# A change to a kernel

A Trainium2 kernel in Tile. Each change is traced through the code before it is run; then its result is given, and at the end why.

## The inputs

From the reference program:

~~~python
D_MODEL = 2048
BATCH = 1
SEQ = 512
DEPTH = 1
MIX_WIDTH = D_MODEL
MLA_WIDTH = D_MODEL // 2
HGRN_WIDTH = MIX_WIDTH - MLA_WIDTH
MLA_HEADS = 8
MLA_V_DIM = MLA_WIDTH // MLA_HEADS
MLA_NOPE_DIM = 128
MLA_ROPE_DIM = 64
MLA_Q_RANK = D_MODEL // 4
MLA_KV_RANK = D_MODEL // 8
ROPE_BASE = 10000.0
Q_BLOCK = 128
HGRN_HEADS = 8
HGRN_KEY_DIM = 128
HGRN_VAL_DIM = HGRN_WIDTH // HGRN_HEADS
HGRN_QK_WIDTH = HGRN_HEADS * HGRN_KEY_DIM
HGRN_CHUNK = 64
D_FF = 4 * D_MODEL
NORM_EPS = 1e-6
N_MOD = 6
IN_WIDTH = MLA_Q_RANK + MLA_KV_RANK + MLA_ROPE_DIM + 3 * HGRN_QK_WIDTH + 2 * HGRN_WIDTH
kernel_name = "hymba_mla_hgrn2_adaln_encoder_layer"
_drawn_inputs = setup_inputs
def setup_inputs(seed: int = 0) -> dict:
    key = jax.random.key(seed)
    ks = jax.random.split(key, 24)
    f32 = jnp.float32
    def nrm(k, shape, fan_in, s=1.0):
        return jax.random.normal(k, shape, f32) * (s * fan_in ** -0.5)
    def gain(k, shape):
        return 1.0 + 0.05 * jax.random.normal(k, shape, f32)
    offs = jax.random.randint(ks[2], (BATCH, 1), 0, 1024, dtype=jnp.int32)
    positions = (jnp.arange(SEQ, dtype=jnp.int32)[None, :] + offs).astype(jnp.int32)
    return {
        "x": jax.random.normal(ks[0], (BATCH, SEQ, D_MODEL), f32),
        "c": jax.random.normal(ks[1], (BATCH, D_MODEL), f32),
        "positions": positions,
        "w_mod": nrm(ks[3], (DEPTH, D_MODEL, N_MOD * D_MODEL), D_MODEL, 0.5),
        "b_mod": 0.01 * jax.random.normal(ks[4], (DEPTH, N_MOD * D_MODEL), f32),
        "pre_mix_g": gain(ks[5], (DEPTH, D_MODEL)),
        "post_mix_g": gain(ks[6], (DEPTH, D_MODEL)),
        "pre_mlp_g": gain(ks[7], (DEPTH, D_MODEL)),
        "post_mlp_g": gain(ks[8], (DEPTH, D_MODEL)),
        "w_in": nrm(ks[9], (DEPTH, D_MODEL, IN_WIDTH), D_MODEL),
        "q_norm_g": gain(ks[10], (DEPTH, MLA_Q_RANK)),
        "kv_norm_g": gain(ks[11], (DEPTH, MLA_KV_RANK)),
        "w_uq": nrm(ks[12], (DEPTH, MLA_Q_RANK, MLA_HEADS * (MLA_NOPE_DIM + MLA_ROPE_DIM)), MLA_Q_RANK),
        "w_ukv": nrm(ks[13], (DEPTH, MLA_KV_RANK, MLA_HEADS * (MLA_NOPE_DIM + MLA_V_DIM)), MLA_KV_RANK),
        "hgrn_norm_g": gain(ks[14], (DEPTH, HGRN_VAL_DIM)),
        "hgrn_lb_logits_fwd": 0.1 * jax.random.normal(ks[15], (DEPTH + 1, HGRN_QK_WIDTH), f32),
        "hgrn_lb_logits_bwd": 0.1 * jax.random.normal(ks[16], (DEPTH + 1, HGRN_QK_WIDTH), f32),
        "w_out": nrm(ks[17], (DEPTH, MIX_WIDTH, D_MODEL), MIX_WIDTH),
        "w_up": nrm(ks[18], (DEPTH, D_MODEL, D_FF), D_MODEL),
        "w_down": nrm(ks[19], (DEPTH, D_FF, D_MODEL), D_FF),
    }
def setup_inputs(seed=0):
    import zlib
    import numpy as np
    out = dict(_drawn_inputs(seed))
    spreads = {}
    factors = {'b_mod': 3.315,
     'post_mix_g': 3.703,
     'pre_mlp_g': 3.606,
     'post_mlp_g': 3.915,
     'q_norm_g': 8.0,
     'kv_norm_g': 8.0,
     'hgrn_norm_g': 17.537,
     'hgrn_lb_logits_fwd': 3.898,
     'hgrn_lb_logits_bwd': 4.306}
    for name, (base, spread) in spreads.items():
        noise = np.random.default_rng([zlib.crc32(name.encode()), seed]).standard_normal(out[name].shape)
        drawn = base * np.exp(spread * noise) if base else spread * noise
        out[name] = __import__('jax').numpy.asarray(drawn.astype(out[name].dtype))
    for name, factor in factors.items():
        out[name] = (out[name] * factor).astype(out[name].dtype)
    return out
~~~

## The kernel

This version passes the check below. Parts that the changes do not touch are left out, as marked.

~~~python
from contextlib import ExitStack
import numpy as np
import concourse.bass as bass
import concourse.tile as tile
from concourse import mybir
from concourse.masks import make_identity
from concourse._compat import with_exitstack
F32 = mybir.dt.float32
F32R = mybir.dt.float32r
I32 = mybir.dt.int32
U8 = mybir.dt.uint8
AF = mybir.ActivationFunctionType
ALU = mybir.AluOpType
AX = mybir.AxisListType
PSUM = bass.MemoryType.PSUM
DRAM = bass.MemoryType.DRAM
P = 128
S = 512
NT = S // P
D = 2048
KD = D // P
FF = 8192
HEADS = 8
EPS = 1e-6
O_Q, O_KV, O_HQ, O_FF, O_FB, O_HI, O_HG = 0, 512, 832, 1856, 2880, 3904, 4928
SM_SCALE = 192.0 ** -0.5
LEVELS = [1, 2, 4, 8, 16, 32, 64]
MAGIC = 12582912.0
PRI = 35
def _pieces(value, n):
    out, rest = [], np.float64(value)
    for _ in range(n):
        p = np.array([rest], np.float32)
        p.view(np.uint32)[:] &= np.uint32(0xFFFFF000)
        out.append(float(p[0]))
        rest = rest - np.float64(p[0])
    return out
@with_exitstack
def encoder_layer(ctx: ExitStack, tc: tile.TileContext, a, out):
    nc = tc.nc
    def pool(name, bufs=1, **kw):
        return tc.tile_pool(name=name, bufs=bufs, reuse_waits="tile", **kw)
    def ap(t, off, dims):
        return bass.AP(t.tensor, t.offset + off, [list(t.ap[0])] + [list(d) for d in dims])
    const = ctx.enter_context(pool("const"))
    stream = ctx.enter_context(pool("stream", 3))
    small = ctx.enter_context(pool("small", 2))
    banks = {}
    def psum(n_mm, n_sd):
        if banks:
            banks["ctx"].close()
        banks["ctx"] = ExitStack()
        banks["mm"] = banks["ctx"].enter_context(pool("mm", n_mm, space=PSUM))
        banks["sd"] = banks["ctx"].enter_context(pool("sd", n_sd, space=PSUM))
    psum(2, 2)
    ctx.callback(lambda: banks["ctx"].close())
    dram = ctx.enter_context(pool("dram", space=DRAM))
    x_d = a["x"][0]
    w_mod, w_in, w_uq, w_ukv = a["w_mod"][0], a["w_in"][0], a["w_uq"][0], a["w_ukv"][0]
    w_out, w_up, w_down = a["w_out"][0], a["w_up"][0], a["w_down"][0]
    x2_d = dram.tile([S, D], F32, name="x2_d")
    def mmt(name):
        return banks["mm"].tile([P, 512], F32, tag="mm", name=name)
    def sdt(name):
        return banks["sd"].tile([P, 512], F32, tag="sd", name=name)
    ident = const.tile([P, P], F32, name="ident")
    make_identity(nc, ident)
    ones = const.tile([P, P], F32, name="ones")
    nc.vector.memset(ones, 1.0)
    eps = const.tile([P, 1], F32, name="eps")
    nc.vector.memset(eps, EPS)
    cols = const.tile([P, 96], F32, name="cols")
    cols2 = const.tile([P, 38], F32, name="cols2")
    cond = const.tile([P, KD], F32, name="cond")
    lbA = const.tile([P, 16], F32, name="lbA")
    lbN = const.tile([P, 16], F32, name="lbN")
    lbB = const.tile([P, 16], F32, name="lbB")
    hgb = const.tile([P, P], F32, name="hgb")
    cosT = const.tile([P, NT, 64], F32, name="cosT")
    sinT = const.tile([P, NT, 64], F32, name="sinT")
    hs = const.tile([P, KD], F32, name="hs")
    hb = const.tile([P, KD], F32, name="hb")
    hs2 = const.tile([P, KD], F32, name="hs2")
    hb2 = const.tile([P, KD], F32, name="hb2")
    def rows(v, lo, hi):
        return v[0, lo * P:hi * P].rearrange("(r p) -> r p", p=P)
    with pool("setup") as sp:
        stc = sp.tile([16, P], F32, name="stc")
        st1 = sp.tile([96, P], F32, name="st1")
        st2 = sp.tile([38, P], F32, name="st2")
        with tc.high_priority(offset=40000):
            nc.scalar.dma_start(stc, rows(a["c"], 0, 16))
            nc.scalar.dma_start(st1[0:16, :], rows(a["pre_mix_g"], 0, 16))
            nc.scalar.dma_start(st1[16:32, :], rows(a["pre_mlp_g"], 0, 16))
            nc.scalar.dma_start(st1[32:64, :], rows(a["b_mod"], 0, 32))
            nc.scalar.dma_start(st1[64:96, :], rows(a["b_mod"], 48, 80))
            nc.scalar.dma_start(st2[0:4, :], rows(a["q_norm_g"], 0, 4))
            nc.scalar.dma_start(st2[4:6, :], rows(a["kv_norm_g"], 0, 2))
            nc.scalar.dma_start(st2[6:22, :], a["hgrn_lb_logits_fwd"].rearrange("l (h p) -> (l h) p", p=P))
            nc.scalar.dma_start(st2[22:38, :], a["hgrn_lb_logits_bwd"].rearrange("l (h p) -> (l h) p", p=P))
            nc.scalar.dma_start(hgb, a["hgrn_norm_g"][0:1, :].partition_broadcast(P)[:, 0, :])
        ps = sdt("ps_c")
        nc.tensor.transpose(ps[:, :16], stc, ident[:16, :16])
        th = sp.tile([P, KD], F32, name="cth")
        nc.scalar.activation(th, ps[:, :16], AF.Tanh, scale=0.5)
        nc.vector.scalar_tensor_tensor(cond, th, 1.0, ps[:, :16], ALU.add, ALU.mult)
        nc.vector.tensor_scalar(cond, cond, 0.5, None, ALU.mult)
        ps = sdt("ps_st1")
        nc.tensor.transpose(ps[:, :96], st1, ident[:96, :96])
        nc.vector.tensor_copy(cols, ps[:, :96])
        ps = sdt("ps_st2")
        nc.tensor.transpose(ps[:, :38], st2, ident[:38, :38])
        nc.vector.tensor_copy(cols2, ps[:, :38])
        lb = sp.tile([P, 16], F32, name="lb")
        mx = sp.tile([P, 16], F32, name="lmx")
        e0 = sp.tile([P, 16], F32, name="le0")
        e1 = sp.tile([P, 16], F32, name="le1")
        for d in range(2):
            l0 = cols2[:, 6 + 16 * d:14 + 16 * d]
            l1 = cols2[:, 14 + 16 * d:22 + 16 * d]
            o = slice(8 * d, 8 * d + 8)
            nc.vector.tensor_tensor(mx[:, o], l0, l1, ALU.max)
# ... lines 123 to 125 left out
        nc.scalar.activation(e1, e1, AF.Exp)
        nc.vector.tensor_tensor(e1, e1, e0, ALU.add)
        nc.vector.reciprocal(e1, e1)
        nc.vector.tensor_tensor(lb, e0, e1, ALU.mult)
        nc.vector.tensor_scalar(lbA, lb, -0.5, 0.5, ALU.mult, ALU.add)
        nc.vector.tensor_scalar(lbN, lb, 0.5, -0.5, ALU.mult, ALU.add)
        nc.vector.tensor_scalar(lbB, lb, 0.5, 0.5, ALU.mult, ALU.add)
    g_mix, g_mlp = cols[:, 0:16], cols[:, 16:32]
    b_sa, b_ca, b_sm, b_cm = cols[:, 32:48], cols[:, 48:64], cols[:, 64:80], cols[:, 80:96]
    gq, gkv = cols2[:, 0:4], cols2[:, 4:6]
    def rope_tables(sp):
        posi = sp.tile([P, NT], I32, name="posi")
        nc.scalar.dma_start(posi, a["positions"][0].rearrange("(t p) -> p t", p=P), allow_slow_non_contiguous=True)
        ifq = sp.tile([P, 32], F32, name="ifq")
        nc.scalar.dma_start(ifq, a["inv_freq"][0:1, :].partition_broadcast(P)[:, 0, :])
        posf = sp.tile([P, NT], F32, name="posf")
        nc.vector.tensor_copy(posf, posi)
        ang = sp.tile([P, NT, 32], F32, name="ang")
        nh = sp.tile([P, NT, 32], F32, name="nh")
        nl = sp.tile([P, NT, 32], F32, name="nl")
        for t in range(NT):
            nc.vector.tensor_scalar(ang[:, t, :], ifq, posf[:, t:t + 1], None, ALU.mult)
        inv2pi = float(np.float32(1.0 / (2.0 * np.pi)))
        nc.vector.tensor_scalar(nl, ang, inv2pi, MAGIC, ALU.mult, ALU.add)
        nc.vector.tensor_scalar(nl, nl, MAGIC, None, ALU.subtract)
        nc.vector.tensor_scalar(nh, nl, 1.0 / 2048.0, MAGIC, ALU.mult, ALU.add)
        nc.vector.tensor_scalar(nh, nh, MAGIC, 2048.0, ALU.subtract, ALU.mult)
        nc.vector.tensor_tensor(nl, nl, nh, ALU.subtract)
        for c in _pieces(2.0 * np.pi, 4):
            nc.vector.scalar_tensor_tensor(ang, nh, -c, ang, ALU.mult, ALU.add)
            nc.vector.scalar_tensor_tensor(ang, nl, -c, ang, ALU.mult, ALU.add)
        pi_lo = float(np.nextafter(np.float32(np.pi), np.float32(0)))
        nc.vector.tensor_scalar(ang, ang, pi_lo, -pi_lo, ALU.min, ALU.max)
        s1 = sp.tile([P, NT, 32], F32, name="s1")
        nc.scalar.activation(s1, ang, AF.Sin)
        sh = sp.tile([P, NT, 32], F32, name="shalf")
        nc.scalar.activation(sh, ang, AF.Sin, scale=0.5)
        nc.vector.tensor_copy(sinT[:, :, 32:64], s1)
        nc.vector.tensor_scalar(sinT[:, :, 0:32], s1, -1.0, None, ALU.mult)
        nc.vector.tensor_tensor(sh, sh, sh, ALU.mult)
        for o in (0, 32):
            nc.vector.tensor_scalar(cosT[:, :, o:o + 32], sh, -2.0, 1.0, ALU.mult, ALU.add)
    def load(pieces, nk, w, own=None):
        raw = own() if own else stream.tile([P, 1024], F32, tag="raw", name="raw", bufs=4)
        v = raw[:, :nk * w].rearrange("p (k n) -> p k n", k=nk)
        off = 0
        for src, n in pieces:
            nc.sync.dma_start(v[:, :, off:off + n], src)
            off += n
        return raw, v
    def split(raw, n):
        H = stream.tile([P, 1024], F32R, tag="wH", name="wH")
        nc.scalar.copy(H[:, :n], raw[:, :n])
        L = stream.tile([P, 1024], F32R, tag="wL", name="wL", bufs=2)
        nc.vector.tensor_tensor(L[:, :n], raw[:, :n], H[:, :n].bitcast(F32), ALU.subtract)
        return H, L
    def wslice(w, k0, nk, c0, n):
        return w[k0 * P:(k0 + nk) * P, c0:c0 + n].rearrange("(k p) n -> p k n", p=P)
    def chunk(pieces, nk, w):
        with tc.high_priority(offset=PRI):
            raw, _ = load(pieces, nk, w)
            H, L = split(raw, nk * w)
        return [t[:, :nk * w].rearrange("p (k n) -> p k n", k=nk) for t in (H, L)]
    def mm3(o, s_h, s_l, m_h, m_l, first, last):
        nc.tensor.matmul(o, s_h, m_h, start=first, stop=False)
        nc.tensor.matmul(o, s_h, m_l, start=False, stop=False)
        nc.tensor.matmul(o, s_l, m_h, start=False, stop=last)
    def hl(h_out, l_out, src):
        nc.scalar.copy(h_out, src)
        nc.vector.tensor_tensor(l_out, src, h_out.bitcast(F32), ALU.subtract)
    def rstd(r, ss, n):
        nc.scalar.activation(r, ss, AF.Sqrt, bias=eps[:, 0:1], scale=1.0 / n)
        nc.vector.reciprocal(r, r)
    def interleave(units, n):
        for _ in range(n):
            if units:
                units.pop(0)()
    def mod_block(accs, spans, fin, own=None):
        st = {}
        w = sum(n for _, n in spans)
        nk = 1024 // w
        def step(c):
            def run():
                with tc.high_priority(offset=PRI):
                    _, v = load([(wslice(w_mod, nk * c, nk, col, n), n) for col, n in spans], nk, w, own)
                    for k in range(nk):
                        kt = nk * c + k
                        if kt == 0:
                            st["acc"] = accs.tile([P, 1024], F32, tag="modacc", name="modacc", bufs=2)
                            nc.vector.tensor_scalar(st["acc"][:, :w], v[:, k, :], cond[:, 0:1], None, ALU.mult)
                        else:
                            nc.vector.scalar_tensor_tensor(st["acc"][:, :w], v[:, k, :], cond[:, kt:kt + 1],
                                                           st["acc"][:, :w], ALU.mult, ALU.add)
            return run
        def end():
            with tc.high_priority(offset=PRI):
                fin(st["acc"])
        return [step(c) for c in range(KD // nk)] + [end]
    def to_cols(h_b, h_s, b_b, b_s, g):
        def fin(acc):
            ps = sdt("modc")
            n = h_b.shape[-1]
            for j in range(2 * n):
                nc.tensor.matmul(ps[:, j:j + 1], acc[:, j * P:(j + 1) * P], ones[:, 0:1], start=True, stop=True)
            nc.vector.tensor_tensor(h_b, ps[:, 0:n], b_b, ALU.add)
            nc.vector.tensor_tensor(h_s, ps[:, n:2 * n], b_s, ALU.add)
            nc.vector.scalar_tensor_tensor(h_s, h_s, 1.0, g, ALU.add, ALU.mult)
        return fin
    def to_row(dst, col, gv, gcol):
        def fin(acc):
            for o in (0, 512):
                bb = gp.tile([P, 512], F32, tag="modb", name="modb", bufs=1)
                nc.sync.dma_start(bb, a["b_mod"][0:1, col + o:col + o + 512].partition_broadcast(P)[:, 0, :])
                gb = gp.tile([P, 512], F32, tag="modg", name="modg", bufs=1)
                nc.sync.dma_start(gb, gv[0:1, gcol + o:gcol + o + 512].partition_broadcast(P)[:, 0, :])
                ps = sdt("modr")
                nc.tensor.matmul(ps, ones, acc[:, o:o + 512], start=True, stop=True)
                d = dst[:, o:o + 512]
                nc.vector.tensor_tensor(d, ps, bb, ALU.add)
                nc.vector.tensor_tensor(d, d, gb, ALU.mult)
        return fin
    def blk(t, i):
        return t[:, 4 * i:4 * i + 4]
    with ExitStack() as ph:
        hp = ph.enter_context(pool("hp"))
        hH = hp.tile([P, KD, S], F32R, name="hH")
        hL = hp.tile([P, KD, S], F32R, name="hL")
        hg = ph.enter_context(pool("hg"))
        masks = hg.tile([P, len(LEVELS), P], U8, name="masks")
        mraw = stream.tile([P, 1024], F32, tag="raw", name="mkraw", bufs=4)
        mv = mraw[:, :len(LEVELS) * P].bitcast(I32).rearrange("p (l t) -> p l t", l=len(LEVELS))
        nc.sync.dma_start(mv, a["masks"].rearrange("l s t -> s l t"))
        nc.gpsimd.tensor_copy(masks, mv)
        gt_t = {}
        def q_tile():
            return hg.tile([P, S], F32, tag="q", name="q", bufs=2)
        def z_tile():
            return hg.tile([P, 2, S], F32, tag="z", name="z", bufs=2)
        def v_tile():
            return hg.tile([P, NT, 256], F32, tag="v", name="v", bufs=2)
        def gate_finish(t, g):
            th = hg.tile([P, S], F32, tag="q", name="gth", bufs=2)
            nc.scalar.activation(th, g[:, t, :], AF.Tanh, scale=0.5)
            nc.gpsimd.tensor_scalar(th, th, 0.5, 0.5, ALU.mult, ALU.add)
            nc.gpsimd.tensor_tensor(g[:, t, :], g[:, t, :], th, ALU.mult)
            gv = g[:, t, :].rearrange("p (h e) -> p h e", h=4)
            nc.gpsimd.tensor_tensor(gv, gv, hgb[:, None, :].broadcast_to([P, 4, P]), ALU.mult)
        def pair_pieces(kind, p, k0, nk):
            o1, o2 = (O_HQ, O_FF) if kind == "qf" else (O_FB, O_HI)
            return [(wslice(w_in, k0, nk, o1 + 256 * p, 256), 256), (wslice(w_in, k0, nk, o2 + 256 * p, 256), 256)]
        def group_pieces(gid, k0, nk):
            kind, p = gid
            if kind == "hg":
                return [(wslice(w_in, k0, nk, O_HG + 512 * p, 512), 512)], 512
            if kind == "ql":
                return [(wslice(w_in, k0, nk, O_Q, 512), 512)], 512
            if kind == "kv":
                return [(wslice(w_in, k0, nk, O_KV, 320), 320)], 320
            return pair_pieces(kind, p, k0, nk), 512
        def bank_mms(gid, n, o, kt, H, L, k, first, last):
            kind = gid[0]
            if kind in ("hg", "ql", "kv"):
                w = 320 if kind == "kv" else 512
                ts_ = slice(n * P, (n + 1) * P)
                mm3(o[:, :w], hH[:, kt, ts_], hL[:, kt, ts_], H[:, k, :], L[:, k, :], first, last)
            elif kind == "qf" or n < 2:
                ns = slice(n * P, (n + 1) * P)
                mm3(o, H[:, k, ns], L[:, k, ns], hH[:, kt, :], hL[:, kt, :], first, last)
            else:
                for t in (2 * n - 4, 2 * n - 3):
                    ts_ = slice(t * P, (t + 1) * P)
# ... lines 297 to 299 left out
        def group_mms(gid, pss, kt, H, L, k, first, last):
            for n in range(4):
                bank_mms(gid, n, pss[n], kt, H, L, k, first, last)
        def run_block(gid, k0, k1, units, per):
            pss = [mmt(f"g{gid[0]}{gid[1]}_{n}") for n in range(4)]
            for kt in range(k0, k1, 2):
                pcs, w = group_pieces(gid, kt, 2)
                H, L = chunk(pcs, 2, w)
                interleave(units, per)
                for n in range(4):
                    for k in range(2):
                        bank_mms(gid, n, pss[n], kt + k, H, L, k, kt + k == k0, kt + k == k1 - 1)
            return pss
        def start_block(gid, k0, k1, units, per, tiles):
# ... lines 314 to 318 left out
            for n, d in enumerate(acc_dst(gid, tiles)):
                ps = mmt(f"s{gid[0]}_{n}")
                for kt in range(k0, k1):
                    H, L = hl_[(kt - k0) // 2]
                    bank_mms(gid, n, ps, kt, H, L, kt % 2, kt == k0, kt == k1 - 1)
                with tc.high_priority(offset=PRI):
                    if k0 == 0:
                        nc.scalar.copy(d, ps)
                    else:
                        nc.vector.tensor_tensor(d, d, ps, ALU.add)
        def acc_dst(gid, tiles):
            kind = gid[0]
            if kind == "hg":
                return [tiles[gid][:, t, :] for t in range(NT)]
            if kind == "qf":
                q0, q1, z0, z1 = tiles[gid]
                return [q0, q1, z0[:, 0, :], z1[:, 0, :]]
            z0, z1, v = tiles[gid]
            return [z0[:, 1, :], z1[:, 1, :], v[:, 0:2, :].rearrange("p a b -> p (a b)"),
                    v[:, 2:4, :].rearrange("p a b -> p (a b)")]
        def evac_direct(gid, pss, tiles):
            d = acc_dst(gid, tiles)
            ctx_ = tc.high_priority(offset=PRI)
            ctx_.__enter__()
            for n in range(4):
                if gid[0] == "qf" and n >= 2 or gid[0] == "bi" and n < 2:
                    nc.scalar.activation(d[n], pss[n], AF.Tanh, scale=0.5)
                else:
                    nc.scalar.copy(d[n], pss[n])
            ctx_.__exit__(None, None, None)
        def hgrn_head(hd, q, z, v, j, gate):
            w = wk
            KR = w.tile([P, 2, S], F32, tag="KR", name="KR")
            QP = w.tile([P, 2, S], F32, tag="QP", name="QP")
            A = w.tile([P, NT, S], F32, tag="A", name="A")
# ... lines 354 to 358 left out
            M = w.tile([P, S], F32, tag="M", name="M", bufs=2)
# ... lines 360 to 367 left out
            for h in LEVELS + [128, 256]:
                if h < 128:
                    M = w.tile([P, S], F32, tag="M", name="M", bufs=2)
# ... lines 371 to 381 left out
                elif h == 128:
# ... lines 383 to 389 left out
                    nc.scalar.copy(ap(A, P, [[1280, 2], [384, 2], [1, P]]),
                                   ps.rearrange("p (x b i) -> p x b i", x=2, b=2))
                else:
                    for b in range(2):
                        ps = sdt("h256")
                        for s in range(2):
                            st = 2 * b + s
                            nc.tensor.matmul(ps[:, s * 256:(s + 1) * 256], KR[:, b, st * P:(st + 1) * P],
                                             QP[:, 1 - b, (1 - b) * 256:(2 - b) * 256], start=True, stop=True)
                        nc.scalar.copy(ap(A, 256 + 768 * b, [[S, 2], [1, 256]]), ps.rearrange("p (x i) -> p x i", x=2))
                np_ = nblk // 2
                if h < 256:
                    kv = ap(KR, 0, [[2 * h, np_], [S + h, 2], [1, h]])
                    if h == 1:
                        nc.vector.tensor_tensor(kv, kv, ap(z, 1, [[2, np_], [S - 1, 2], [0, 1]]), ALU.mult)
                        for d in range(2):
                            qv = QP[:, 1 - d, 1 - d::2]
                            nc.vector.tensor_tensor(qv, qv, z[:, d, d::2], ALU.mult)
                    else:
                        qv = ap(QP, 0, [[2 * h, np_], [S + h, 2], [1, h]])
                        nc.vector.tensor_tensor(kv, kv, ap(T, 1, [[2, np_], [nblk - 1, 2], [0, h]]), ALU.mult)
                        nc.vector.tensor_tensor(qv, qv, ap(T, nblk + 1, [[2, np_], [nblk - 1, 2], [0, h]]), ALU.mult)
                if h < 128:
                    odd = LEVELS.index(h) % 2
                    T2 = w.tile([P, 3, np_], F32, tag=f"T{2 + odd}", name="T2")
                    if h == 1:
                        zv = z.rearrange("p d (x i) -> p d x i", i=2)
                        nc.gpsimd.tensor_tensor(T2[:, 0:2, :], zv[:, :, :, 0], zv[:, :, :, 1], ALU.mult)
                        nc.gpsimd.tensor_tensor(T2[:, 2, :], zv[:, 0, :, 0], zv[:, 0, :, 1], ALU.mult)
                    else:
                        nc.gpsimd.tensor_tensor(T2, ap(T, 0, [[nblk, 3], [2, np_]]), ap(T, 1, [[nblk, 3], [2, np_]]),
                                                ALU.mult)
                    T = T2
                    nblk = np_
            ops = sdt("ho")
            for t in range(NT):
                for s in range(NT):
                    nc.tensor.matmul(ops[:, t * P:(t + 1) * P], A[:, s, t * P:(t + 1) * P],
                                     v[:, s, j * P:(j + 1) * P], start=(s == 0), stop=(s == NT - 1))
            r_t = w.tile([P, S], F32, tag="M", name="rt", bufs=2).rearrange("p (t e) -> p t e", t=NT)
            ss = small.tile([P, NT], F32, tag="ss", name="ss")
# ... lines 431 to 433 left out
            for t in range(NT):
                nc.vector.scalar_tensor_tensor(r_t[:, t, :], ops[:, t * P:(t + 1) * P], ss[:, t:t + 1],
                                               gate[:, t, (hd % 4) * P:(hd % 4 + 1) * P], ALU.mult, ALU.mult)
            ps = sdt("hT")
            for t in range(NT):
                nc.tensor.transpose(ps[:, t * P:(t + 1) * P], r_t[:, t, :], ident)
            hl(recH[:, :, hd, :], recL[:, :, hd, :], ps.rearrange("p (t s) -> p t s", t=NT))
        def hgrn_pair(p, tiles, raw):
            q0, q1, z0, z1 = tiles[("qf", p)]
            v = tiles[("bi", p)][2]
            for j, (q, z) in enumerate(((q0, z0), (q1, z1))):
                if raw:
                    nc.scalar.activation(z, z, AF.Tanh, scale=0.5)
                hgrn_head(2 * p + j, q, z, v, j, gt_t[p // 2])
        def pair_tiles(kind, p, tiles):
            if kind == "qf":
                tiles[("qf", p)] = [q_tile(), q_tile(), z_tile(), z_tile()]
            else:
                tiles[("bi", p)] = tiles[("qf", p)][2:] + [v_tile()]
        tiles = {}
        with pool("start", side="right") as stp:
            xn = stp.tile([P, NT, D], F32, name="xn")
            ss = small.tile([P, NT], F32, tag="ssl", name="ssx")
            def mraw():
                return stp.tile([P, 1024], F32, tag="mraw", name="mraw", bufs=4)
            bounds = [0, 2, 4, 8, 12, 16]
            mod = []
            for i in range(5):
                k0, k1 = bounds[i], bounds[i + 1]
                w = (k1 - k0) * P
                ks = slice(k0, k1)
                mod.append(mod_block(hg, [(P * k0, w), (2048 + P * k0, w)],
                                     to_cols(hb[:, ks], hs[:, ks], b_sa[:, ks], b_ca[:, ks], g_mix[:, ks]), mraw))
            with tc.high_priority(offset=15000):
                cuts = [0, 1, 2, 4, len(mod[0])]
                for t in range(NT):
                    with tc.high_priority(offset=PRI):
                        nc.sync.dma_start(xn[:, t, :], x_d[t * P:(t + 1) * P, :])
                    for u in mod[0][cuts[t]:cuts[t + 1]]:
                        u()
            with tc.high_priority(offset=10000):
                for t in range(NT):
                    junk = hL[:, 12:16, :].rearrange("p k s -> p (k s)")
                    nc.scalar.activation(junk, xn[:, t, :], AF.Square, accum_out=ss[:, t:t + 1])
                    rstd(ss[:, t:t + 1], ss[:, t:t + 1], D)
                    nc.scalar.activation(xn[:, t, :], xn[:, t, :], AF.Copy, scale=ss[:, t:t + 1])
            g0 = hg.tile([P, NT, 512], F32, tag="gate", name="gate", bufs=2)
            gt_t[0] = g0
            tiles[("hg", 0)] = g0
            pair_tiles("qf", 0, tiles)
            pair_tiles("bi", 0, tiles)
            g1 = hg.tile([P, NT, 512], F32, tag="gate", name="gate", bufs=2)
            gt_t[1] = g1
            order = [("hg", 0), ("qf", 0), ("bi", 0)]
            res = [banks["mm"].tile([P, 512], F32, tag="res", name=f"res{t}", bufs=4) for t in range(NT)]
            for i in range(5):
                k0, k1 = bounds[i], bounds[i + 1]
                with tc.high_priority(offset=PRI):
                    for kt in range(k0, k1):
                        ps = sdt("xT")
                        for t in range(NT):
                            nc.tensor.transpose(ps[:, t * P:(t + 1) * P], xn[:, t, kt * P:(kt + 1) * P], ident)
                        hv = stp.tile([P, S], F32, tag="hv", name="hv", bufs=2)
                        nc.scalar.activation(hv, ps, AF.Identity, scale=hs[:, kt:kt + 1], bias=hb[:, kt:kt + 1])
                        nc.scalar.copy(hH[:, kt, :], hv)
                        nc.gpsimd.tensor_tensor(hL[:, kt, :], hv, hH[:, kt, :].bitcast(F32), ALU.subtract)
                nxt = mod[i + 1] if i < 4 else []
                for gid in order:
                    start_block(gid, k0, k1, nxt, 2, tiles)
                for kt in range(k0, k1, 2):
                    pcs, w = group_pieces(("hg", 1), kt, 2)
                    H, L = chunk(pcs, 2, w)
                    interleave(nxt, 2)
                    for k in range(2):
                        group_mms(("hg", 1), res, kt + k, H, L, k, kt + k == 0, kt + k == KD - 1)
                interleave(nxt, len(nxt))
            for t in range(NT):
                nc.scalar.copy(g1[:, t, :], res[t])
            for t in range(NT):
                gate_finish(t, g0)
                gate_finish(t, g1)
        psum(5, 3)
        with pool("trig", side="right") as tp:
            rope_tables(tp)
        recp = ctx.enter_context(pool("recp", side="right"))
        recH = recp.tile([P, NT, 8, P], F32R, name="recH")
        recL = recp.tile([P, NT, 8, P], F32R, name="recL")
        wk_ctx = ExitStack()
        wk = wk_ctx.enter_context(pool("wk", side="right"))
        units = []
        for i in range(4):
            units += mod_block(hg, [(3 * 2048 + 512 * i, 512), (4 * 2048 + 512 * i, 512)],
                               to_cols(blk(hb2, i), blk(hs2, i), blk(b_sm, i), blk(b_cm, i), blk(g_mlp, i)))
        hgrn_pair(0, tiles, True)
        for p in range(1, 4):
            for kind in ("qf", "bi"):
                gid = (kind, p)
                pss = run_block(gid, 0, KD, units, 1)
                pair_tiles(kind, p, tiles)
                evac_direct(gid, pss, tiles)
# ... lines 534 to 537 left out
        kvH = front.tile([P, 2, S], F32R, name="kvH")
        kvL = front.tile([P, 2, S], F32R, name="kvL")
        qlH = front.tile([P, 4, S], F32R, name="qlH")
        qlL = front.tile([P, 4, S], F32R, name="qlL")
        krr = small.tile([P, NT, 64], F32, tag="krr", name="krr", bufs=1)
        for gid, w, dH, dL, gain in ((("kv", 0), 256, kvH, kvL, gkv), (("ql", 0), 512, qlH, qlL, gq)):
            pss = run_block(gid, 0, KD, units, 1)
            if w == 256:
                t4 = v_tile()
                dst = [t4[:, t, :] for t in range(NT)]
            else:
                t2 = [z_tile(), z_tile()]
                dst = [t2[t // 2][:, t % 2, :] for t in range(NT)]
            ss = small.tile([P, NT], F32, tag="ssl", name="ssl")
            hi = tc.high_priority(offset=PRI)
            hi.__enter__()
            for t in range(NT):
                nc.scalar.activation(dst[t], pss[t][:, :w], AF.Square, accum_out=ss[:, t:t + 1])
                if w == 256:
                    nc.vector.tensor_copy(krr[:, t, :], pss[t][:, 256:320])
            rstd(ss, ss, w)
            for t in range(NT):
                nc.vector.tensor_scalar(dst[t], pss[t][:, :w], ss[:, t:t + 1], None, ALU.mult)
            hi.__exit__(None, None, None)
            for kt in range(w // P):
                ps = sdt("latT")
                for t in range(NT):
                    nc.tensor.transpose(ps[:, t * P:(t + 1) * P], dst[t][:, kt * P:(kt + 1) * P], ident)
                nc.scalar.activation(dH[:, kt, :], ps, AF.Copy, scale=gain[:, kt:kt + 1])
                nc.vector.scalar_tensor_tensor(dL[:, kt, :], ps, gain[:, kt:kt + 1], dH[:, kt, :].bitcast(F32),
                                               ALU.mult, ALU.subtract)
        interleave(units, len(units))
    attp = ctx.enter_context(pool("attp"))
    atH = attp.tile([P, NT, 8, P], F32R, name="atH")
    atL = attp.tile([P, NT, 8, P], F32R, name="atL")
    with ExitStack() as ph:
        rop = ph.enter_context(pool("rop"))
        QS = rop.tile([P, HEADS, S], F32R, name="QS")
        KS = rop.tile([P, S], F32R, name="KS")
        KX = rop.tile([P, S], F32R, name="KX")
        def rotate(dst, src, t, n, tmp):
            c = cosT[:, t, :][:, None, :].broadcast_to([P, n, 64])
            nc.vector.tensor_tensor(dst, src, c, ALU.mult)
            for o in (0, 32):
                s_ = sinT[:, t, o:o + 32][:, None, :].broadcast_to([P, n, 32])
                nc.vector.tensor_tensor(tmp[:, :, o:o + 32], src[:, :, 32 - o:64 - o], s_, ALU.mult)
            nc.vector.tensor_tensor(dst, dst, tmp, ALU.add)
        with pool("rtmp", 2) as rt:
            ps = sdt("krT")
            for t in range(NT):
                rk = rt.tile([P, 2, 64], F32, tag="rk", name="rk")
                tmp = rt.tile([P, 1, 64], F32, tag="rkt", name="rkt")
# ... lines 590 to 594 left out
            for k0 in range(0, 4, 2):
                src = w_uq[k0 * P:(k0 + 2) * P, :].rearrange("(k p) (h c) -> p k h c", p=P, c=192)
                with tc.high_priority(offset=PRI):
                    raw = stream.tile([P, 1024], F32, tag="raw", name="raw", bufs=4)
# ... lines 599 to 601 left out
                    H, L = split(raw, 1024)
# ... lines 603 to 608 left out
            for t in range(NT):
                rq = rt.tile([P, HEADS, 2, 64], F32, tag="rq", name="rq")
                tmp = rt.tile([P, HEADS, 64], F32, tag="rqt", name="rqt")
# ... lines 612 to 624 left out
        def weights(pp):
            with tc.high_priority(offset=PRI):
                raw = stream.tile([P, 1024], F32, tag="raw", name="raw", bufs=4)
                rv = raw.rearrange("p (k h c) -> p k h c", k=4, h=2)
                src = w_uq.rearrange("(k p) (h c) -> p k h c", p=P, c=192)
                for j in range(2):
                    nc.sync.dma_start(rv[:, :, j, :], src[:, :, 2 * pp + j, 0:P])
                qw = [t.rearrange("p (k h c) -> p k h c", k=4, h=2) for t in split(raw, 1024)]
            kw = [t.rearrange("p k (h b c) -> p k h b c", h=2, b=2)
                  for t in chunk([(wslice(w_ukv, 0, 2, 512 * pp, 512), 512)], 2, 512)]
            wts[pp] = qw + kw
        def project(hd):
# ... lines 637 to 643 left out
            qH = hd_p.tile([P, S], F32R, tag="qH", name="qH")
            qL = hd_p.tile([P, S], F32R, tag="qL", name="qL")
# ... lines 646 to 649 left out
            kH = hd_p.tile([P, S], F32R, tag="kH", name="kH")
            kL = hd_p.tile([P, S], F32R, tag="kL", name="kL")
            hl(kH, kL, ps)
            qk[hd] = (qH, qL, kH, kL)
            if j == 0:
                vH = hd_p.tile([P, NT, 256], F32R, tag="vH", name="vH")
                vL = hd_p.tile([P, NT, 256], F32R, tag="vL", name="vL")
# ... lines 657 to 667 left out
        def scores(hd, t):
# ... lines 669 to 674 left out
            st = small.tile([P, 4], F32, tag="sm", name="sm", bufs=4)
            nc.vector.reduce_max(st[:, 0:1], ps, axis=AX.X)
            nc.vector.tensor_scalar(st[:, 1:2], st[:, 0:1], -SM_SCALE, None, ALU.mult)
            pe = hd_p.tile([P, S], F32, tag="pe", name="pe")
# ... lines 679 to 682 left out
        def flip(hd, t):
            if t == 0:
                pt_t[hd] = (hd_p.tile([P, NT, S], F32R, tag="pH", name="pH", bufs=1),
                            hd_p.tile([P, NT, S], F32R, tag="pL", name="pL", bufs=1))
            pH, pL = pt_t[hd]
            pe = pe_t.pop((hd, t))
            pt = mmt("pT")
            for k in range(NT):
                nc.tensor.transpose(pt[:, k * P:(k + 1) * P], pe[:, k * P:(k + 1) * P], ident)
            ts_ = slice(t * P, (t + 1) * P)
            hl(pH[:, :, ts_], pL[:, :, ts_], pt.rearrange("p (k s) -> p k s", k=NT))
        def weigh(hd):
            pp, j = hd // 2, hd % 2
            vH, vL = vv[pp]
            pH, pL = pt_t.pop(hd)
            ps = mmt("av")
            for k in range(NT):
                mm3(ps, vH[:, k, j * P:(j + 1) * P], vL[:, k, j * P:(j + 1) * P], pH[:, k, :], pL[:, k, :],
                    k == 0, k == NT - 1)
            hl(atH[:, :, hd, :], atL[:, :, hd, :], ps.rearrange("p (t s) -> p t s", t=NT))
# ... lines 703 to 723 left out
    def cat(kt):
        return (atH, atL, kt) if kt < 8 else (recH, recL, kt - 8)
    gp = ctx.enter_context(pool("gp"))
    G = gp.tile([P, D], F32, name="G")
    with ExitStack() as ph:
        wo = ph.enter_context(pool("wo"))
        GA = wo.tile([P, D], F32, name="GA")
        mix = wo.tile([P, NT, D], F32, name="mix")
        ssm = small.tile([P, NT, 4], F32, tag="ssm", name="ssm", bufs=1)
# ... lines 733 to 737 left out
        def project_out(c, toks, per):
            pss = {t: mmt(f"wo{t}") for t in toks}
            for i in range(0, KD, 2):
                H, L = chunk([(wslice(w_out, kts[i], 2, 512 * c, 512), 512)], 2, 512)
# ... lines 742 to 748 left out
            for t in toks:
                jk = wo.tile([P, S], F32, tag="jk", name="jk", bufs=1)
                nc.scalar.activation(jk, pss[t], AF.Square, accum_out=ssm[:, t, c:c + 1])
                nc.vector.tensor_tensor(mix[:, t, cs], pss[t], GA[:, cs], ALU.mult)
        def residual(t):
            xr = wo.tile([P, D], F32, tag="xr", name="xr", bufs=2)
            nc.sync.dma_start(xr, x_d[t * P:(t + 1) * P, :])
            m = mix[:, t, :]
            r = small.tile([P, 2], F32, tag="r2", name="r2")
# ... lines 758 to 764 left out
            for g in range(4):
# ... lines 766 to 768 left out
                hv = wo.tile([P, S], F32, tag="hv2", name="hv2", bufs=2)
# ... lines 770 to 786 left out
    with ExitStack() as ph:
        ml = ph.enter_context(pool("ml"))
        y = ml.tile([P, NT, D], F32, name="y")
# ... lines 790 to 793 left out
        NG = FF // 512
        def up(g, halves=((0, 4),)):
            pss = [mmt(f"up{n}") for n in range(4)]
            for t0, t1 in halves:
                for k0 in range(0, KD, 2):
                    H, L = chunk([(wslice(w_up, k0, 2, 512 * g, 512), 512)], 2, 512)
# ... lines 800 to 807 left out
            uH = ml.tile([P, 4, S], F32R, tag="uH", name="uH", bufs=2)
            uL = ml.tile([P, 4, S], F32R, tag="uL", name="uL", bufs=2)
            for n in range(4):
                r = ml.tile([P, S], F32, tag="relu", name="relu", bufs=2)
# ... lines 812 to 815 left out
        def down(g, u):
            uH, uL = u
            for c in range(4):
                pss = [mmt(f"dn{t}") for t in range(NT)]
                for k0 in range(0, 4, 2):
                    H, L = chunk([(wslice(w_down, 4 * g + k0, 2, 512 * c, 512), 512)], 2, 512)
# ... lines 822 to 832 left out
        def down_last(g, u):
            uH, uL = u
            held = []
            for i in range(8):
                c, k0 = i // 2, 2 * (i % 2)
                with tc.high_priority(offset=PRI):
# ... lines 839 to 841 left out
                    H = ap(dH, o, [[1, 1024]])
                    L = ap(dL, o, [[1, 1024]])
                    hl(H, L, raw)
                held.append((ap(dH, o, [[512, 2], [1, 512]]), ap(dL, o, [[512, 2], [1, 512]])))
            for t in range(NT):
                ts_ = slice(t * P, (t + 1) * P)
                xr = ml.tile([P, D], F32, tag="x2r", name="x2r")
                nc.sync.dma_start(xr, x2_d[t * P:(t + 1) * P, :])
                r = small.tile([P, 6], F32, tag="r6", name="r6")
                for c in range(4):
                    cs = slice(512 * c, 512 * c + 512)
                    ps = mmt(f"dl{t}")
                    for k in range(4):
                        H, L = held[2 * c + k // 2]
# ... lines 856 to 858 left out
                    jk = ml.tile([P, S], F32, tag="relu", name="yjk", bufs=2)
# ... lines 860 to 873 left out
_INS = ["x", "c", "positions", "w_mod", "b_mod", "pre_mix_g", "post_mix_g", "pre_mlp_g", "post_mlp_g", "w_in",
        "q_norm_g", "kv_norm_g", "w_uq", "w_ukv", "hgrn_norm_g", "hgrn_lb_logits_fwd", "hgrn_lb_logits_bwd",
        "w_out", "w_up", "w_down"]
def _constants():
    s = np.arange(P)[:, None]
    t = np.arange(P)[None, :]
    masks = np.stack([((s // h) ^ 1) == (t // h) for h in LEVELS]).astype(np.int32)
    inv_freq = (10000.0 ** (-np.arange(32) / 32.0)).astype(np.float32)
    return {"masks": masks, "inv_freq": inv_freq[None, :]}
def build(nc, shapes):
    aps = {n: nc.dram_tensor(f"in_{n}_dram", s, mybir.dt.from_np(np.dtype(d)), kind="ExternalInput").ap()
           for n, (s, d) in shapes.items()}
    out = nc.dram_tensor("out_0_dram", (1, S, D), F32, kind="ExternalOutput").ap()
    with tile.TileContext(nc) as tc:
        encoder_layer(tc, aps, out[0])
def kernel(**inputs):
    import concourse.bacc as bacc
    from concourse.bass_utils import run_bass_kernel_spmd
    arrays = {n: np.ascontiguousarray(inputs[n]) for n in _INS}
    arrays.update(_constants())
    nc = bacc.Bacc("TRN2", target_bir_lowering=False, num_devices=1)
    build(nc, {n: (v.shape, v.dtype) for n, v in arrays.items()})
    r = run_bass_kernel_spmd(nc, [{f"in_{n}_dram": v for n, v in arrays.items()}], core_ids=[0])
    return r.results[0]["out_0_dram"]
~~~

## The check

Each version is built for the chip and then run in the instruction-level simulator with its race detector on. The run must end, and the outputs must be finite and agree with the reference within bounds. A version can fail by a data race, a semaphore race, a deadlock, NaN or inf, wrong values, a read of memory that it has not written, or a refusal by the build. The simulator fills memory that was never written with NaN and refuses most reads of bytes that still belong to an earlier tile. Tile gives a tile its slot at its first write; tiles of one tag take their slots in the order in which the code first writes them, while other ready work may be reordered; a deadlock over slots is found when the kernel is built. The race detector takes semaphore waits and drains, with what follows from them, as order. Queue order serves between TensorE's matmuls and transposes, except in the row-tile case below; on another engine it does not order a compute instruction's write after an earlier compute instruction's read, whatever the distance. It also counts as data races, when nothing orders them, two engines on one PSUM bank and 32-partition quadrant, reads included; two matmuls from different row tiles of one tiling mode into one bank and quadrant; and two Pool instructions in which different Q7 cores both read or both write the same 16 partitions, the cores being counted from each operand's start partition. A wait on an engine's compute instruction covers its earlier compute instructions. Most reads of SBUF or PSUM bytes last written under another tensor's name are refused, padding included.

## Change 1, to the kernel above

~~~diff
--- before.py
+++ after.py
@@ -85,31 +85,36 @@
     def rows(v, lo, hi):
         return v[0, lo * P:hi * P].rearrange("(r p) -> r p", p=P)
     with pool("setup") as sp:
-        stc = sp.tile([16, P], F32, name="stc")
-        st1 = sp.tile([96, P], F32, name="st1")
-        st2 = sp.tile([38, P], F32, name="st2")
+        stc = sp.tile([P, P], F32, tag="st", name="stc")
         with tc.high_priority(offset=40000):
-            nc.scalar.dma_start(stc, rows(a["c"], 0, 16))
+            nc.scalar.dma_start(stc[0:16, :], rows(a["c"], 0, 16))
+        ps = sdt("ps_c")
+        nc.tensor.transpose(ps[:, :16], stc[0:16, :], ident[:16, :16])
+        th = sp.tile([P, KD], F32, name="cth")
+        nc.scalar.activation(th, ps[:, :16], AF.Tanh, scale=0.5)
+        nc.vector.scalar_tensor_tensor(cond, th, 1.0, ps[:, :16], ALU.add, ALU.mult)
+        nc.vector.tensor_scalar(cond, cond, 0.5, None, ALU.mult)
+        st1 = sp.tile([P, P], F32, tag="st", name="st1")
+        with tc.high_priority(offset=14000):
             nc.scalar.dma_start(st1[0:16, :], rows(a["pre_mix_g"], 0, 16))
             nc.scalar.dma_start(st1[16:32, :], rows(a["pre_mlp_g"], 0, 16))
             nc.scalar.dma_start(st1[32:64, :], rows(a["b_mod"], 0, 32))
             nc.scalar.dma_start(st1[64:96, :], rows(a["b_mod"], 48, 80))
-            nc.scalar.dma_start(st2[0:4, :], rows(a["q_norm_g"], 0, 4))
-            nc.scalar.dma_start(st2[4:6, :], rows(a["kv_norm_g"], 0, 2))
-            nc.scalar.dma_start(st2[6:22, :], a["hgrn_lb_logits_fwd"].rearrange("l (h p) -> (l h) p", p=P))
-            nc.scalar.dma_start(st2[22:38, :], a["hgrn_lb_logits_bwd"].rearrange("l (h p) -> (l h) p", p=P))
-            nc.scalar.dma_start(hgb, a["hgrn_norm_g"][0:1, :].partition_broadcast(P)[:, 0, :])
-        ps = sdt("ps_c")
-        nc.tensor.transpose(ps[:, :16], stc, ident[:16, :16])
-        th = sp.tile([P, KD], F32, name="cth")
-        nc.scalar.activation(th, ps[:, :16], AF.Tanh, scale=0.5)
-        nc.vector.scalar_tensor_tensor(cond, th, 1.0, ps[:, :16], ALU.add, ALU.mult)
-        nc.vector.tensor_scalar(cond, cond, 0.5, None, ALU.mult)
         ps = sdt("ps_st1")
-        nc.tensor.transpose(ps[:, :96], st1, ident[:96, :96])
+        nc.tensor.transpose(ps[:, :96], st1[:96, :], ident[:96, :96])
         nc.vector.tensor_copy(cols, ps[:, :96])
+    g_mix, g_mlp = cols[:, 0:16], cols[:, 16:32]
+    b_sa, b_ca, b_sm, b_cm = cols[:, 32:48], cols[:, 48:64], cols[:, 64:80], cols[:, 80:96]
+    gq, gkv = cols2[:, 0:4], cols2[:, 4:6]
+    def lower_bounds(sp):
+        st2 = sp.tile([P, P], F32, name="st2")
+        nc.scalar.dma_start(st2[0:4, :], rows(a["q_norm_g"], 0, 4))
+        nc.scalar.dma_start(st2[4:6, :], rows(a["kv_norm_g"], 0, 2))
+        nc.scalar.dma_start(st2[6:22, :], a["hgrn_lb_logits_fwd"].rearrange("l (h p) -> (l h) p", p=P))
+        nc.scalar.dma_start(st2[22:38, :], a["hgrn_lb_logits_bwd"].rearrange("l (h p) -> (l h) p", p=P))
+        nc.scalar.dma_start(hgb, a["hgrn_norm_g"][0:1, :].partition_broadcast(P)[:, 0, :])
         ps = sdt("ps_st2")
-        nc.tensor.transpose(ps[:, :38], st2, ident[:38, :38])
+        nc.tensor.transpose(ps[:, :38], st2[:38, :], ident[:38, :38])
         nc.vector.tensor_copy(cols2, ps[:, :38])
         lb = sp.tile([P, 16], F32, name="lb")
         mx = sp.tile([P, 16], F32, name="lmx")
@@ -130,9 +135,6 @@
         nc.vector.tensor_scalar(lbA, lb, -0.5, 0.5, ALU.mult, ALU.add)
         nc.vector.tensor_scalar(lbN, lb, 0.5, -0.5, ALU.mult, ALU.add)
         nc.vector.tensor_scalar(lbB, lb, 0.5, 0.5, ALU.mult, ALU.add)
-    g_mix, g_mlp = cols[:, 0:16], cols[:, 16:32]
-    b_sa, b_ca, b_sm, b_cm = cols[:, 32:48], cols[:, 48:64], cols[:, 64:80], cols[:, 80:96]
-    gq, gkv = cols2[:, 0:4], cols2[:, 4:6]
     def rope_tables(sp):
         posi = sp.tile([P, NT], I32, name="posi")
         nc.scalar.dma_start(posi, a["positions"][0].rearrange("(t p) -> p t", p=P), allow_slow_non_contiguous=True)
@@ -170,7 +172,10 @@
         v = raw[:, :nk * w].rearrange("p (k n) -> p k n", k=nk)
         off = 0
         for src, n in pieces:
-            nc.sync.dma_start(v[:, :, off:off + n], src)
+            dst = v[:, :, off:off + n]
+            if src.shape[1] != nk:
+                dst = dst[:, 0].rearrange("p (g c) -> p g c", g=2)
+            nc.sync.dma_start(dst, src)
             off += n
         return raw, v
     def split(raw, n):
@@ -204,10 +209,16 @@
         st = {}
         w = sum(n for _, n in spans)
         nk = 1024 // w
+        def source(k0, nk):
+            (c0, n), c1 = spans[0], spans[-1][0]
+            if nk > 1 or len(spans) == 1:
+                return [(wslice(w_mod, k0, nk, col, n), n) for col, n in spans]
+            src = wslice(w_mod, k0, nk, c0, c1 - c0 + D)
+            return [(src[:, 0].rearrange("p (g c) -> p g c", c=D)[:, :, 0:n], 2 * n)]
         def step(c):
             def run():
                 with tc.high_priority(offset=PRI):
-                    _, v = load([(wslice(w_mod, nk * c, nk, col, n), n) for col, n in spans], nk, w, own)
+                    _, v = load(source(nk * c, nk), nk, w, own)
                     for k in range(nk):
                         kt = nk * c + k
                         if kt == 0:
@@ -465,10 +476,10 @@
                 mod.append(mod_block(hg, [(P * k0, w), (2048 + P * k0, w)],
                                      to_cols(hb[:, ks], hs[:, ks], b_sa[:, ks], b_ca[:, ks], g_mix[:, ks]), mraw))
             with tc.high_priority(offset=15000):
-                cuts = [0, 1, 2, 4, len(mod[0])]
+                cuts = [0, 2, 4, 6, len(mod[0])]
                 for t in range(NT):
                     with tc.high_priority(offset=PRI):
-                        nc.sync.dma_start(xn[:, t, :], x_d[t * P:(t + 1) * P, :])
+                        nc.scalar.dma_start(xn[:, t, :], x_d[t * P:(t + 1) * P, :])
                     for u in mod[0][cuts[t]:cuts[t + 1]]:
                         u()
             with tc.high_priority(offset=10000):
@@ -514,6 +525,7 @@
                 gate_finish(t, g1)
         psum(5, 3)
         with pool("trig", side="right") as tp:
+            lower_bounds(tp)
             rope_tables(tp)
         recp = ctx.enter_context(pool("recp", side="right"))
         recH = recp.tile([P, NT, 8, P], F32R, name="recH")
~~~

### Trace

1. Hunks in the diff's order.
   - Setup: `stc` and `st1` become [128,128] tiles of tag "st" in the one-buffer pool `setup`. `st1` DMA priority goes from 40000 to 14000.
   - The `st2` loads, the `hgb` load, the `cols2` transpose and the `lb*` arithmetic move into `lower_bounds(sp)`. The slice names `g_mix`, `b_*`, `gq`, `gkv` are bound earlier.
   - `load`: a source whose dim 1 differs from nk gets a destination regrouped with g=2.
   - `mod_block`: `source` merges two spans into one DMA when nk is 1.
   - `cuts` becomes [0,2,4,6,len], and the `xn` loads move from SP to the ACT queue.
   - `lower_bounds(tp)` is called in the `trig` pool, before `rope_tables(tp)`.

2. Tag "st". Could the shared slot hang or mix data? `stc` is written in rows 0:16 and read by the transpose `stc[0:16, :]`. That is its only reader, and it stands in the code before the first write of `st1`. `st1` takes the slot once that transpose is done. The transpose needs only `stc`, `ident` and an sd slot, none of which depends on `st1`. Rows 0:16, 16:32, 32:64 and 64:96 of `st1` are all written, and `st1[:96, :]` reads exactly those. No cycle and no unwritten row.

3. Priority and queue. Can the ACT queue block itself? The `st1` DMAs wait for a TensorE transpose that needs the `stc` DMA, issued on the same ACT queue and earlier, since tiles of one tag take their slots in the order in which the code first writes them. The `xn` DMAs read only DRAM. `mod[0]`'s end unit reads `cols` through `b_b`, `b_s` and `g`. Those reads follow `nc.vector.tensor_copy(cols, ps[:, :96])` in the code, so the dependence is recorded whatever the priorities. sd slots go in code order: ps_c, ps_st1, then modc. `ps_st1` is evacuated by that copy, which needs nothing of modc.

4. `source`, first block: spans (0,256) and (2048,256), w = 512, nk = 2. The branch `nk > 1` returns the old list. Each source is [128,2,256], shape[1] = 2 = nk, so the destination is unchanged.

5. `source`, block i=2: bounds 4 to 8, spans (512,512) and (2560,512), w = 1024, nk = 1. The width is c1-c0+D = 2048+2048 = 4096 from column 512. `src[:, 0]` is [128,4096], regrouped to [128,2,2048] and cut to [128,2,512]. Group 0 is columns 512..1023 and group 1 is 2560..3071, as before. In `load`, shape[1] = 2 against nk = 1, so `dst[:, 0]` of [128,1024] becomes [128,2,512]. Shapes agree, and the order in `acc` stays span 0 then span 1.

6. Last merged trip: `hb2`/`hs2` units with i=3, c0 = 6144+1536 = 7680. The end column is 7680+4096 = 11776, inside 12288. The last k row block is 15, rows 1920..2047. In bounds. A single span of 1024 columns would take `len(spans) == 1` and give shape[1] = 1 = nk. `chunk` callers printed with nk = 2 pass sources with dim 1 = 2, including the 320-column kv one, so the new branch stays off.

7. `cuts`: `mod[0]` has KD//2 + 1 = 9 entries. The slices are 0:2, 2:4, 4:6, 6:9, so all nine run once and in order. The `mraw` tiles are written in code order with four buffers, each read by the accumulate in its own unit.

8. Moved reads: each name written by `lower_bounds` needs its first reader. `cols2` holds `gq` and `gkv`. They are only views when bound; their reads are `gain[:, kt:kt + 1]` in the latent loop, after the `trig` block. `lbA`, `lbN`, `lbB` have no printed reader before `hgrn_pair(0, ...)`; the readers lie in the partly left-out `hgrn_head`, first called after `trig`. These close.

9. `hgb` is the remaining name. Its only write is now `nc.scalar.dma_start(hgb, a["hgrn_norm_g"][0:1, :].partition_broadcast(P)[:, 0, :])` inside `lower_bounds`. A printed reader is in `gate_finish`: `nc.gpsimd.tensor_tensor(gv, gv, hgb[:, None, :].broadcast_to([P, 4, P]), ALU.mult)`. Who calls it first? Inside `with pool("start", side="right")`, after the res copies, `for t in range(NT): gate_finish(t, g0); gate_finish(t, g1)`. For t=0 it reads `hgb`, and all eight calls to t=3 read it. Only after that block come `psum(5, 3)`, `with pool("trig", ...)` and `lower_bounds(tp)`.

10. Could scheduling put the DMA ahead of those reads? The DMA depends on no result of `gate_finish`, and its queue may be idle early. Dependences, however, are formed from access history in code order. The eight Pool reads come first and the DMA is a later write of the same bytes, so the edge is write-after-read and the DMA waits for the reads. No earlier write exists: the old one in `setup` is removed, and `const.tile([P, P], F32, name="hgb")` writes nothing. The reads therefore meet bytes that no instruction wrote, in a tile that has not had its first write. This holds on every schedule.

11. Remaining place: the `trig` pool. `st2` is [128,128], 512 bytes per partition, rows 0:4, 4:6, 6:22, 22:38 written and `st2[:38, :]` read. `ps_st2` comes from the new three-buffer sd pool. The growth is small beside the `start` space just released (`xn` alone is 32 KiB per partition). `ident[:38, :38]` is written long before. No fault there.

12. Weighing. The merged DMA, the cuts, the shared "st" slot and the ACT queue close. The certain fault is the first `gate_finish` reading `hgb` before its only write. Unwritten memory is NaN-filled, so NaN would spread if the read were let through, but the check meets the unwritten read first. A build-time complaint about a tile read before its first write is the smaller alternative. The forecast is a read of never-written memory.

Verdict before the run: it reads memory that it has not written, or goes out of bounds (chance of passing: 2 in 100).

### Result

The version read memory that it had not written, or went out of bounds.

~~~text
RuntimeError: Attempt to read data for sbuf tensor hgb_88 (id: 15) accessed memory that's uninitialized
~~~

## Trying a fix

Step 9 found this fault: `hgb_88` in the message is the const tile `hgb`, whose `hgb` load the change moved into `lower_bounds`. The load must precede the `gate_finish` calls in code order; the setup block does so without moving the `st2` work.

~~~diff
--- before.py
+++ after.py
@@ -101,4 +101,5 @@
             nc.scalar.dma_start(st1[32:64, :], rows(a["b_mod"], 0, 32))
             nc.scalar.dma_start(st1[64:96, :], rows(a["b_mod"], 48, 80))
+            nc.scalar.dma_start(hgb, a["hgrn_norm_g"][0:1, :].partition_broadcast(P)[:, 0, :])
         ps = sdt("ps_st1")
         nc.tensor.transpose(ps[:, :96], st1[:96, :], ident[:96, :96])
@@ -113,5 +114,4 @@
         nc.scalar.dma_start(st2[6:22, :], a["hgrn_lb_logits_fwd"].rearrange("l (h p) -> (l h) p", p=P))
         nc.scalar.dma_start(st2[22:38, :], a["hgrn_lb_logits_bwd"].rearrange("l (h p) -> (l h) p", p=P))
-        nc.scalar.dma_start(hgb, a["hgrn_norm_g"][0:1, :].partition_broadcast(P)[:, 0, :])
         ps = sdt("ps_st2")
         nc.tensor.transpose(ps[:, :38], st2[:38, :], ident[:38, :38])
~~~

The load fills all 128 columns of `hgb` on all 128 partitions, and the eight Pool reads follow it in code order, so each waits for it. It has its own const tile and reads only DRAM, adding no slot dependence and no SBUF. Outside `lower_bounds`, `cols2` and the `lb` tiles are still first read after `trig` on every printed line. What remains is a second fault in a left-out reader or a changed schedule, which seems small. Chance of passing: 93 in 100.

The patched version passed the check.

The pass confirms that loading `hgb` in setup ends the unwritten read and that the rest of the change stands with it in the simulator; the patched version was not run on a chip. This cures the fault and adds no needless order. It gives up only the deferral of the `hgb` load. The merged DMA, the shared slot and the new `cuts` were not tested alone.

## Why change 1 failed

The rule that decides the case is that dependences follow code order, so a write placed after a read cannot feed it. Before the change the load stood in `setup`, ahead of every `gate_finish` in the code.

A chip would be harmed too (not run): the code multiplies both gate tiles by whatever bytes `hgb` holds, instead of by `hgrn_norm_g`.

The trace in hindsight. The forecast was right. Step 9 decided it, and step 10 closed the way out through scheduling. The recount agrees: nine entries in `mod[0]`, end column 11776, eight `gate_finish` calls, 32 KiB per partition for `xn`. The result settles step 12's open alternative: the build accepted the kernel, and the simulator refused the read. The failing run did not by itself clear the merged DMA or the "st" slot. The patched version keeps both and passed. Step 8's view of `lbA`, `lbN` and `lbB` rested partly on left-out `hgrn_head` lines. The patched version still writes them in `lower_bounds(tp)`, and its pass agrees with that view.

To carry over. When setup loads are moved into a later helper, take each tile the helper writes and find its first reader in code order, looking inside nested functions called before the helper. A tile with a different consumer from its neighbours, as `hgb` had here, needs its own check.
